# A change to a kernel

A Trainium2 kernel in Tile for eight cores. Each change is traced through the code before it is run; then its result is given, and at the end why.

## The inputs

From the reference program:

~~~python
D_MODEL = 2048
BATCH = 1
SEQ = 256
DEPTH = 1
N_HEADS = 8
HEAD_DIM = 128
N_KV_HEADS = 2
ATTN_WIDTH = N_HEADS * HEAD_DIM
KV_WIDTH = N_KV_HEADS * HEAD_DIM
IDX_HEADS = 16
IDX_DIM = 64
TOPK_MAX = 256
Q_BLOCK = 128
N_BUCKETS = 32
MAX_DISTANCE = 128
POOL_WINDOWS = (2, 4, 8, 16)
N_POOL_GROUPS = 4
POOL_WIDTH = 1024
POOL_GROUP = POOL_WIDTH // N_POOL_GROUPS
PEER_HEADS = 8
PEER_KEYS = 128
PEER_QDIM = 256
PEER_TOPK = 16
N_EXPERTS = PEER_KEYS * PEER_KEYS
PEER_CHUNK = 128
EPS = 1e-6
NEG = -1e30
SPLITS = (ATTN_WIDTH, KV_WIDTH, KV_WIDTH, IDX_HEADS * IDX_DIM, IDX_DIM, IDX_HEADS, POOL_WIDTH, D_MODEL, D_MODEL)
IN_WIDTH = sum(SPLITS)
kernel_name = 'hybrid_dsa_pool_peer_block'
_drawn_inputs = setup_float32
def setup_float32(seed: int = 0) -> dict:
    key = jax.random.key(0)
    ks = jax.random.split(key, 20)
    f32 = jnp.float32
    nrm = lambda k, shape, s: jax.random.normal(k, shape, f32) * s
    return {
        'x': nrm(ks[0], (BATCH, SEQ, D_MODEL), 1.0),
        'c': nrm(ks[1], (BATCH, D_MODEL), 1.0),
        'w_ada': nrm(ks[2], (DEPTH, D_MODEL, 6 * D_MODEL), 0.5 * D_MODEL ** -0.5),
        'b_ada': nrm(ks[3], (DEPTH, 6 * D_MODEL), 0.01),
        'g_norm1': 1.0 + nrm(ks[4], (DEPTH, D_MODEL), 0.05),
        'g_norm2': 1.0 + nrm(ks[5], (DEPTH, D_MODEL), 0.05),
        'w_in': nrm(ks[6], (DEPTH, D_MODEL, IN_WIDTH), D_MODEL ** -0.5),
        'g_q': 1.0 + nrm(ks[7], (DEPTH, HEAD_DIM), 0.05),
        'g_k': 1.0 + nrm(ks[8], (DEPTH, HEAD_DIM), 0.05),
        'rel_bias': nrm(ks[9], (N_BUCKETS, N_HEADS), 0.5),
        'pool_w': nrm(ks[10], (DEPTH, N_POOL_GROUPS, POOL_GROUP, POOL_GROUP), POOL_GROUP ** -0.5),
        'pool_scale': 1.0 + nrm(ks[11], (DEPTH, POOL_WIDTH), 0.05),
        'w_attn_br': nrm(ks[12], (DEPTH, ATTN_WIDTH, D_MODEL), ATTN_WIDTH ** -0.5),
        'w_pool_br': nrm(ks[13], (DEPTH, POOL_WIDTH, D_MODEL), POOL_WIDTH ** -0.5),
        'w_out': nrm(ks[14], (DEPTH, D_MODEL, D_MODEL), D_MODEL ** -0.5),
        'w_peer_q': nrm(ks[15], (DEPTH, D_MODEL, PEER_HEADS * PEER_QDIM), D_MODEL ** -0.5),
        'peer_keys': nrm(ks[16], (DEPTH, PEER_HEADS, 2, PEER_KEYS, PEER_QDIM // 2), (PEER_QDIM // 2) ** -0.5),
        'peer_u': nrm(ks[17], (DEPTH, N_EXPERTS, D_MODEL), D_MODEL ** -0.5),
        'peer_v': nrm(ks[18], (DEPTH, N_EXPERTS, D_MODEL), PEER_HEADS ** -0.5),
    }
def setup_float32(seed=0):
    import zlib
    import numpy as np
    out = dict(_drawn_inputs(seed))
    spreads = {}
    factors = {'b_ada': 5.24,
     'g_norm1': 4.403,
     'g_norm2': 15.885,
     'g_q': 8.0,
     'g_k': 8.0,
     'rel_bias': 3.022,
     'pool_scale': 6.214}
    for name, (base, spread) in spreads.items():
        noise = np.random.default_rng([zlib.crc32(name.encode()), seed]).standard_normal(out[name].shape)
        drawn = base * np.exp(spread * noise) if base else spread * noise
        out[name] = __import__('jax').numpy.asarray(drawn.astype(out[name].dtype))
    for name, factor in factors.items():
        out[name] = (out[name] * factor).astype(out[name].dtype)
    return out
def setup_inputs():
    return {k: jnp.asarray(v).astype(jnp.bfloat16) for k, v in setup_float32(0).items()}
~~~

## The kernel

This version passes the check below. Parts that the changes do not touch are left out, as marked.

~~~python
import math
import ml_dtypes
import numpy as np
import concourse.bass as bass
from concourse import mybir
F32 = mybir.dt.float32
BF16 = mybir.dt.bfloat16
U32 = mybir.dt.uint32
ALU = mybir.AluOpType
ACTF = mybir.ActivationFunctionType
AX = mybir.AxisListType
GROUPS = [list(range(8))]
EPS = 1e-6
ZP = 272
DEPTH = 4
def input_shard_spec():
    c = ("core_a", "core_b", "hbm")
    return {
        "w_attn_br": (None, None, c),
        "w_pool_br": (None, None, c),
        "w_out": (None, None, c),
        "w_peer_q": (None, None, c),
# ... lines 23 to 29 left out
def _bucket(dist):
    n = np.maximum(dist, 0)
    nf = np.maximum(n, 1).astype(np.float32)
    large = 16 + (np.log(nf / np.float32(16)) / math.log(8) * 16).astype(np.int32)
    return np.where(n < 16, n, np.minimum(large, 31))
# ... lines 35 to 53 left out
def kernel(tc, ins, outs):
# ... lines 55 to 63 left out
    toep_d = nc.dram_tensor("toep_scratch", [1, 512], BF16)
    pid = nc.sync.partition_id()
    vpid = nc.vector.partition_id()
    apid = nc.scalar.partition_id()
    from contextlib import ExitStack, nullcontext
    with ExitStack() as es:
        P = es.enter_context(tc.tile_pool(name="persist", bufs=1))
        W = es.enter_context(tc.tile_pool(name="work", bufs=2))
        PS = es.enter_context(tc.tile_pool(name="ps", bufs=3, space=bass.MemoryType.PSUM))
        FI = es.enter_context(tc.tile_pool(name="fi", bufs=2, space=bass.MemoryType.PSUM))
        TU = es.enter_context(tc.tile_pool(name="tu", bufs=2, space=bass.MemoryType.PSUM))
        TR = es.enter_context(tc.tile_pool(name="tr", bufs=1, space=bass.MemoryType.PSUM))
        def mmt():
            return PS.tile([128, 512], F32, name="mm", tag="mm")
        def fit():
            return FI.tile([128, 512], F32, name="fi", tag="fi")
        def p(name, shape, dt=F32):
            return P.tile(shape, dt, name=name)
        def f256(name, shape=(128, 256)):
            return W.tile(list(shape), F32, name=name, tag="f256", bufs=7)
        def g256(name, shape=(128, 256)):
            return W.tile(list(shape), F32, name=name, tag="g256", bufs=3)
        R = es.enter_context(tc.tile_pool(name="overlay", bufs=1))
        sizes = {F32: 4, BF16: 2, U32: 4}
        mid = [92672]
        def ov(off, name, shape, dt=F32, bufs=1):
            return R.tile(shape, dt, name=name, offset=off, bufs=bufs)
        def md(name, shape, dt=F32):
            n = int(np.prod(shape[1:])) * sizes[dt]
            t = ov(mid[0], name, shape, dt)
            mid[0] += -(-n // 32) * 32
            assert mid[0] <= 119296, mid[0]
            return t
        def after(d, op):
            tc.add_manual_dep(
                d.ins, op.ins.name,
                mybir.DependencyInfo(mybir.DependencyClass.Sync, mybir.DependencyReason.DATA),
                reason="behind an exchange",
            )
        bulkq = []
        def bulk(out, in_):
            with tc.issue_after(bulkq[-1].ins) if bulkq else nullcontext():
                d = nc.sync.dma_start(out=out, in_=in_)
            if len(bulkq) >= DEPTH:
                tc.add_manual_dep(
                    d.ins, bulkq[-DEPTH].ins.name,
                    mybir.DependencyInfo(mybir.DependencyClass.Sync, mybir.DependencyReason.DATA),
                    reason="bounded load queue",
                )
            bulkq.append(d)
        def bulk_j(dst, src, n=4):
            m = dst.shape[1] // n
            for i in range(n):
                bulk(dst[:, i * m : i * m + m, :], src[:, i * m : i * m + m, :])
        m1_all = p("m1_all", [128, 8, 4])
        EB = 143872
# ... lines 120 to 129 left out
        ) as cc:
            sems = iter(cc.sems)
            def bcast(dst, src, **kw):
                s = next(sems)
                n0 = len(nc.cur_bb.bb.instructions)
                inc = cc.remote_dma_broadcast_einops(dst, src, remote_sem=s, **kw)
                trig = nc.cur_bb.bb.instructions[-1]
                assert len(nc.cur_bb.bb.instructions) > n0
                cc.wait_inc(s, inc, acquire=[dst])
                return trig
            c_sb = p("c_sb", [128, 16], BF16)
            nc.sync.dma_start(out=c_sb[:], in_=ins["c"][0].rearrange("(p j) -> p j", j=16))
            x_nat = ov(68096, "x_nat", [128, 2, 2048], BF16)
            for t in range(2):
# ... lines 144 to 151 left out
            ones = p("ones", [128, 128])
            nc.vector.memset(ones[:], 1.0)
            epsc = p("epsc", [128, 1])
            nc.vector.memset(epsc[:], EPS)
            ioti = W.tile([128, 128], mybir.dt.int32, name="ioti", tag="sw")
            nc.gpsimd.iota(ioti[:], pattern=[[1, 128]], base=0, channel_multiplier=0)
            iot8 = p("iot8", [128, 128, 8], BF16)
            nc.gpsimd.tensor_copy(iot8[:], ioti[:].unsqueeze(2).to_broadcast([128, 128, 8]))
            wada = ins["w_ada"][0].rearrange("(p j) c -> p j c", j=16)
            def load_ada(m, t):
                bulk_j(t, wada[:, :, bass.ds(pid * 256 + 2048 * m, 256)])
                return t
            def ada_buf(i):
                return ov(76288 + 8192 * (i % 2), f"ada{i}", [128, 16, 256], BF16)
            oh = p("oh", [32, 512], BF16)
            nc.gpsimd.dma_start(out=oh[:], in_=onehot_d[:, :])
            relb = p("relb", [32, 1], BF16)
            with nc.allow_non_contiguous_dma(reason="one column"):
                nc.gpsimd.dma_start(out=relb[:], in_=ins["rel_bias"][:, :])
            prow = p("prow", [128, 128], BF16)
            nc.vector.memset(prow[:], 0.0)
            bada = ins["b_ada"][0].rearrange("(m c) -> m c", m=6)
            for h in range(2):
                nc.sync.dma_start(out=prow[h * 6 : h * 6 + 6, :], in_=bada[:, bass.ds(pid * 256 + 128 * h, 128)])
            nc.gpsimd.dma_start(out=prow[12:28, :], in_=ins["g_norm1"][0].rearrange("(j p) -> j p", p=128))
            nc.gpsimd.dma_start(out=prow[30:31, :], in_=ins["pool_scale"][:, :])
            nc.gpsimd.dma_start(out=prow[31:32, :], in_=ins["g_q"][:, :])
            nc.gpsimd.dma_start(out=prow[32:33, :], in_=ins["g_k"][:, :])
            nc.sync.dma_start(
                out=prow[28:30, :], in_=ins["g_norm2"][0].rearrange("(j p) -> j p", p=128)[bass.ds(pid * 2, 2), :]
            )
            adas = {0: load_ada(0, ada_buf(0)), 1: load_ada(1, ada_buf(1))}
            win = ins["w_in"][0].rearrange("(j p) c -> p j c", p=128)
            wi = ov(16384, "wi", [128, 16, 208], BF16)
            bulk(wi[:, :, 128:208], win[:, :, 2560:2640])
            bulk_j(wi[:, :, 0:128], win[:, :, bass.ds(pid * 128 + 1536, 128)])
            n_m1 = len(bulkq) - 2
            pair = p("pair", [128, 2])
            nc.sync.dma_start(out=pair[64:80, :], in_=pair_d[bass.ds(pid, 1), :, :].rearrange("o p c -> (o p) c"))
            wq = ov(23040, "wq", [128, 16, 256], BF16)
            wv = ov(31232, "wv", [128, 16, 256], BF16)
            bulk_j(wq[:, :, 128:256], win[:, :, bass.ds((pid // 4) * 128 + 1024, 128)])
            bulk_j(wv[:, :, 0:128], win[:, :, bass.ds((pid // 4) * 128 + 1280, 128)])
            bulk_j(wq[:, :, 0:128], win[:, :, bass.ds(pid * 128, 128)])
            bulk_j(wv[:, :, 128:256], win[:, :, bass.ds(pid * 128 + 2640, 128)])
            with tc.issue_after(bulkq[-1].ins):
                pw = p("pw", [128, 2, 128], BF16)
                nc.sync.dma_start(out=pw[:], in_=ins["pool_w"][0, 0].rearrange("(t p) e -> p t e", p=128))
                cau = p("cau", [64, 128])
                for hf in range(2):
                    for t in range(2):
                        nc.sync.dma_start(
                            out=cau[hf * 32 + t * 16 : hf * 32 + t * 16 + 16, :],
                            in_=causal_d[bass.ds(pid * 16 + 128 * t, 16), hf * 128 : hf * 128 + 128],
                        )
                sel = p("sel", [128, 2, 96])
                nc.sync.dma_start(out=sel[:], in_=sel_d[:, :].rearrange("p (t q) -> p t q", t=2))
                band = md("band", [128, 2, 256])
                nc.sync.dma_start(out=band[:], in_=band_d[bass.ds(pid, 1), :, :].rearrange("o (t p) c -> p (o t) c", p=128))
            uview = ins["peer_u"][0].rearrange("(b p) d -> p b d", p=128)
            uns = {}
            def load_u(b):
                uns[b] = W.tile([128, 2048], BF16, name="un", tag="un", bufs=4)
                for i in range(2):
                    bulk(uns[b][:, i * 1024 : i * 1024 + 1024], uview[:, b, i * 1024 : i * 1024 + 1024])
            wg = ov(43520, "wg", [128, 16, 512], BF16)
            bulk_j(wg[:, :, 0:256], win[:, :, bass.ds(pid * 256 + 3664, 256)])
            bulk_j(wg[:, :, 256:512], win[:, :, bass.ds(pid * 256 + 5712, 256)])
            wab = ov(119296, "wab", [128, 8, 256], BF16)
            wpb = ov(123392, "wpb", [128, 8, 256], BF16)
            wo = ov(127488, "wo", [128, 16, 256], BF16)
            wpq = ov(135680, "wpq", [128, 16, 256], BF16)
            bulk_j(wpb, ins["w_pool_br"][0].rearrange("(k p) c -> p k c", p=128), 2)
            bulk_j(wab, ins["w_attn_br"][0].rearrange("(k p) c -> p k c", p=128), 2)
            bulk_j(wo, ins["w_out"][0].rearrange("(k p) c -> p k c", p=128))
            n_mk = len(bulkq) - 4
            adas[2] = load_ada(2, ada_buf(2))
            adas[4] = load_ada(4, ov(16384, "ada4", [128, 16, 256], BF16))
            adas[3] = load_ada(3, ov(24576, "ada3", [128, 16, 256], BF16))
            kn = p("kn", [128, 2, 128], BF16)
            bulk(kn, ins["peer_keys"][0, 0].rearrange("t n d -> n t d"))
            bulk_j(wpq, ins["w_peer_q"][0].rearrange("(k p) c -> p k c", p=128))
            for b in range(3):
                load_u(b)
            n_z = len(bulkq) - 6
            cf = p("cf", [128, 16])
            cf_act = nc.scalar.activation(cf[:], c_sb[:], ACTF.Silu)
            warm = p("warm", [128, 1])
            with tc.issue_after(cf_act.ins):
                nc.scalar.activation(warm[:], ones[:, 0:1], ACTF.Sqrt)
            cs = p("cs", [128, 16, 2], BF16)
            nc.vector.tensor_copy(cs[:, :, 0], cf[:])
            nc.vector.tensor_sub(cs[:, :, 1], cf[:], cs[:, :, 0])
            mod = p("mod", [128, 12])
            lastmm = [None]
            def ada_part(ms, ps):
                for m in ms:
                    for h in range(2):
                        o = (h * 6 + m) * 2
                        for j in range(16):
                            lastmm[0] = nc.tensor.matmul(
                                ps[:, o : o + 2], adas[m][:, j, h * 128 : h * 128 + 128], cs[:, j, :],
                                start=(j == 0), stop=(j == 15),
                            )
                lo, n = min(ms), len(ms)
                psv = ps[:, 0:24].rearrange("p (h m u) -> p h m u", h=2, m=6)[:, :, lo : lo + n, :]
                dst = mod[:].rearrange("p (h m) -> p h m", h=2)[:, :, lo : lo + n]
                bb = pt[:, 0:12].rearrange("p (h m) -> p h m", h=2)[:, :, lo : lo + n]
                tmp = W.tile([128, 2, n], F32, name="adat", tag="adat")
                nc.vector.tensor_tensor(tmp[:], bb, psv[:, :, :, 0], ALU.add)
                nc.vector.tensor_add(dst, tmp[:], psv[:, :, :, 1])
            junk = ov(59904, "junk", [128, 2048], BF16)
            ssx = p("ssx", [128, 3])
            junk2 = ov(64000, "junk2", [128, 2048], BF16)
            nc.scalar.activation(junk[:], x_nat[:, 0, :], ACTF.Square, accum_out=ssx[:, 0:1])
            nc.vector.tensor_tensor_reduce(
                junk2[:, 0:1024], x_nat[:, 1, 0:1024], x_nat[:, 1, 0:1024], 1.0, 0.0, ALU.mult, ALU.add,
                accum_out=ssx[:, 1:2],
            )
            nc.scalar.activation(junk2[:, 1024:2048], x_nat[:, 1, 1024:2048], ACTF.Square, accum_out=ssx[:, 2:3])
            nc.vector.tensor_add(ssx[:, 1:2], ssx[:, 1:2], ssx[:, 2:3])
            rst = p("rst", [128, 2])
            nc.vector.tensor_scalar(rst[:], ssx[:, 0:2], 1.0 / 2048, EPS, ALU.mult, ALU.add)
            nc.scalar.activation(rst[:], rst[:], ACTF.Sqrt)
            nc.vector.reciprocal(rst[:], rst[:])
            rbp = mmt()
            for t in range(2):
                dg = W.tile([128, 128], F32, name="dg", tag="dg")
# ... lines 280 to 283 left out
            pt_ps = TR.tile([128, 128], BF16, name="trp", tag="tr")
# ... lines 285 to 295 left out
            trow = W.tile([1, 512], BF16, name="trow", tag="eq", bufs=1)
# ... lines 297 to 299 left out
            def keep_warm(anchor, n):
                ps = fit()
                with tc.issue_after(anchor.ins):
                    for i in range(n):
                        nc.tensor.matmul(ps[:], identb[:], iot8[:, 0:64, :], start=True, stop=True)
# ... lines 305 to 320 left out
            for h in range(2):
                am = W.tile([128, 1], F32, name="am", tag="am")
                am_op = nc.vector.tensor_tensor(am[:], a1ps[h][:, 0:1], pt[:, h * 6 + 1 : h * 6 + 2], ALU.add)
                m1_copy = nc.vector.tensor_tensor(m1[:, 2 * h + 1 : 2 * h + 2], a1ps[h][:, 1:2], am[:], ALU.add)
            after(bulkq[n_m1], am_op)
            m1_trig = bcast(m1_all[:], m1[:], repeat="R p f -> S p R f")
            bias = md("bias", [128, 2, 256], BF16)
# ... lines 328 to 334 left out
            for j0 in range(0, 16, 4):
                tp = TU.tile([128, 4, 256], BF16, name="trx", tag="tu")
                with tc.issue_after(ada_last.ins if j0 > 8 else ada0_last.ins) if j0 >= 8 else nullcontext():
                    for j in range(4):
                        for t in range(2):
# ... lines 340 to 342 left out
                            )
                with tc.issue_after(m1_copy.ins) if j0 >= 8 else nullcontext():
                    nc.vector.tensor_tensor(
                        xh[:, j0 : j0 + 4, :], tp[:], rb[:].unsqueeze(1).to_broadcast([128, 4, 256]), ALU.mult
# ... lines 347 to 355 left out
            for j in range(16):
# ... lines 357 to 359 left out
                t32 = f256("t32")
                eng = nc.gpsimd if j % 2 else nc.vector
                t32_last = eng.tensor_scalar(t32[:], xh[:, j, :], a1[:, j : j + 1], sh1[:, j : j + 1], ALU.mult, ALU.add)
                nc.vector.tensor_sub(hl[:, j, :], t32[:], hh[:, j, :])
# ... lines 364 to 366 left out
            for i in range(16 + lag):
                for src, j in ((hh, i), (hl, i - lag)):
                    if 0 <= j < 16:
                        f, l = src is hh and j == 0, src is hl and j == 15
                        with tc.issue_after(prev.ins) if prev else nullcontext():
                            nc.tensor.matmul(ik_ps[0:80, 0:256], wi[:, j, 128:208], src[:, j, :], start=f, stop=l)
                            idx_last = nc.tensor.matmul(iq_ps[:, 0:256], wi[:, j, 0:128], src[:, j, :], start=f, stop=l)
# ... lines 374 to 380 left out
            iw_ps = TR.tile([128, 2, 2], F32, name="iwp", tag="tr")
# ... lines 382 to 401 left out
            def emit_u(b, anchor, split=True, act_after=None):
                ut_b = ov(4096 * b, f"uT{b}", [128, 16, 128], BF16)
                for half in range(2):
                    tp = TU.tile([128, 8, 128], BF16, name="tru", tag="tu")
                    with tc.issue_after(anchor.ins):
                        for k in range(8):
                            kk = half * 8 + k
                            last = nc.tensor.transpose(tp[:, k, :], uns[b][:, kk * 128 : kk * 128 + 128], identb[:])
                    dst = ut_b[:, half * 8 : half * 8 + 8, :]
                    if half and split:
                        nc.vector.tensor_copy(dst, tp[:])
                    else:
                        with tc.issue_after(act_after.ins) if act_after else nullcontext():
                            nc.scalar.copy(dst, tp[:])
                uT[b] = ut_b
                return last
            uT = {}
            def colmajor(wt, c0, srcs):
                ps = fit()
                n = len(srcs) * 16
                i = 0
                for j in range(16):
                    for src in srcs:
                        lastmm[0] = nc.tensor.matmul(
                            ps[:, 0:256], wt[:, j, c0 : c0 + 128], src[:, j, :], start=(i == 0), stop=(i == n - 1)
                        )
                        i += 1
                return ps
            rn_act = [None]
            norm_mm = [None]
            def head_norm(ps, n, i, name, nps, anchor=None, act_anchor=None):
                raw = md(f"{name}r", [128, n])
                gcol = p(f"gcol{i}", [128, 1])
                nc.vector.tensor_scalar_mul(gcol[:], pt[:, 31 + i : 32 + i], 1.0 if i else 128 ** -0.5)
                nc.scalar.activation(raw[:], ps[:, 0:n], ACTF.Copy, scale=gcol[:])
                sq = g256("sq")
                nc.scalar.activation(sq[:, 0:n], ps[:, 0:n], ACTF.Square)
                with tc.issue_after(anchor.ins) if anchor else nullcontext():
                    norm_mm[0] = nc.tensor.matmul(nps[:, 0:n], ones[:], sq[:, 0:n], start=True, stop=True)
                rn = g256("rn")
                with tc.issue_after(act_anchor.ins) if act_anchor else nullcontext():
                    rn_act[0] = nc.scalar.activation(
                        rn[:, 0:n], nps[:, 0:n], ACTF.Abs_reciprocal_sqrt, bias=epsc[:], scale=1.0 / 128
# ... lines 445 to 469 left out
            def select_matmuls(anchor):
                for i in range(4):
                    hf, t = i // 2, i % 2
                    with tc.issue_after(anchor.ins):
                        last = nc.tensor.matmul(
                            sc_ps[0:64, 0:128], sel[:, t, 32 - 32 * hf : 96 - 32 * hf],
                            sc_all[:, t, hf * 128 : hf * 128 + 128], start=(i == 0), stop=(i == 3),
                        )
                return last
            q_ps = fit()
            q_half = None
            for i in range(32):
                src, j = (hh, hl)[i % 2], i // 2
                with tc.issue_after((q_half or kv_last).ins) if i in (0, 16) else nullcontext():
                    q_last = nc.tensor.matmul(
                        q_ps[:, 0:256], wq[:, j, 0:128], src[:, j, :], start=(i == 0), stop=(i == 31)
# ... lines 486 to 492 left out
            def pool_part(t):
                ps = fit()
                for j in range(16):
                    last = nc.tensor.matmul(
                        ps[:, 0:128], hh[:, j, t * 128 : t * 128 + 128], wv[:, j, 128:256],
                        start=(j == 0), stop=(j == 15),
                    )
                plf_ps.append(ps)
                return last
            with tc.issue_after(q_last.ins):
# ... lines 503 to 515 left out
            tpx = TU.tile([128, 2, 256], BF16, name="trxo", tag="tu")
# ... lines 517 to 526 left out
            for i in range(8):
                nc.vector.max(m8[:, i, :], cur[:])
                if i < 7:
                    nxt = W.tile([64, 128], F32, name="scw", tag="f256", bufs=7)
                    mr_op = nc.vector.match_replace(nxt[:], m8[:, i, :], cur[:], -3.0e38)
                    cur = nxt
            after(bulkq[n_mk], mr_op)
            both = p("both", [32, 64])
            thr0 = p("thr0", [32, 1])
# ... lines 536 to 560 left out
            def gate(i, anchor, act_after=None):
                with tc.issue_after(anchor.ins):
                    ps = colmajor(wg, i * 128, (hh,))
                gate_last.append(lastmm[0])
                with tc.issue_after(act_after.ins) if act_after else nullcontext():
                    gate_act[0] = nc.scalar.activation(sg[:, i, :], ps[:, 0:256], ACTF.Tanh, scale=0.5)
            v_sb = md("v_sb", [128, 2, 128], BF16)
            tpv = TR.tile([128, 2, 128], BF16, name="trv", tag="tr")
# ... lines 569 to 582 left out
            for t in range(2):
                ps = lps[t]
                lg = f256("lg")
                mx = W.tile([128, 1], F32, name="mx", tag="mx")
# ... lines 587 to 593 left out
                sm = W.tile([128, 1], F32, name="sm", tag="sm")
                pe_act = nc.scalar.activation(pe[:], lg[:], ACTF.Exp, bias=mx[:], accum_out=sm[:])
                pes.append((pe, sm))
            gate(0, lg_last, pe_act)
            gate(1, gate_last[0], pe_act)
            pTs = md("pTs", [128, 2, 256], BF16)
            for t in range(2):
                pe, sm = pes[t]
                nc.vector.reciprocal(sm[:], sm[:])
                pb = W.tile([128, 256], BF16, name="pb", tag="pb")
                nc.vector.tensor_scalar_mul(pb[:], pe[:], sm[:])
                tp = TR.tile([128, 2, 128], BF16, name="trp2", tag="tr")
# ... lines 606 to 644 left out
        ) as cc:
# ... lines 646 to 648 left out
            for dh in range(2):
# ... lines 650 to 653 left out
                        ps[:, 0:256], wpb[:, k, dh * 128 : dh * 128 + 128], pl_all[:, k, :], start=(k == 0), stop=(k == 7)
                    )
                t1 = f256("t1m")
                nc.vector.scalar_tensor_tensor(t1[:], sg[:, 2 + dh, :], 1.0, ps[:, 0:256], ALU.add, ALU.mult)
                t1s.append(t1)
            for dh in range(2):
                ps = mmt()
                for k in range(8):
                    y_last = nc.tensor.matmul(
                        ps[:, 0:256], wab[:, k, dh * 128 : dh * 128 + 128], o_all[:, k, :], start=(k == 0), stop=(k == 7)
                    )
                t2 = f256("t2m")
                nc.vector.scalar_tensor_tensor(t2[:], sg[:, dh, :], 1.0, ps[:, 0:256], ALU.add, ALU.mult)
                mg_add = nc.vector.tensor_add(mg[:, dh, :], t2[:], t1s[dh][:])
                mg_trig = bcast(mg_all[:, dh], mg[:, dh, :], repeat="R p t -> S p R t")
            with tc.issue_after(y_last.ins):
                ada_part([2], fit())
                ada_part([4], fit())
            keep_warm(lastmm[0], 6)
            gth = p("gth", [128, 2])
            nc.vector.tensor_scalar_mul(gth[:], modv[:, :, 2], 0.5)
            x1 = ov(EB, "x1", [128, 2, 256])
            zh = ov(EB + 11264, "zh", [128, 2, ZP], BF16)
            sqs = []
            a2 = p("a2", [128, 2])
            nc.vector.scalar_tensor_tensor(a2[:], modv[:, :, 4], 1.0, pt[:, 28:30], ALU.add, ALU.mult)
            wps = [mmt(), mmt()]
            def wo_part(h, dh):
                for k in range(8):
                    last = nc.tensor.matmul(
                        wps[h][:, 0:256], wo[:, k * 2 + dh, h * 128 : h * 128 + 128], mg_all[:, dh, k, :],
                        start=(dh + k == 0), stop=(dh * 8 + k == 15),
                    )
                return last
            wo_last = wo_part(0, 0)
            with tc.issue_after(wo_last.ins):
                wo_last = wo_part(1, 0)
            with tc.issue_after(wo_last.ins):
                ada_part([3], fit())
            with tc.issue_after(mg_add.ins):
                nc.vector.memset(zh[:, :, 256:ZP], 0.0)
                nc.vector.tensor_copy(zh[:, :, 256], modv[:, :, 3])
            wo_last = lastmm[0]
            for h in range(2):
                with tc.issue_after(wo_last.ins):
                    wo_last = wo_part(h, 1)
                ps = wps[h]
                nc.vector.scalar_tensor_tensor(
                    x1[:, h, :], ps[:, 0:256], gth[:, h : h + 1], xo[:, h, :], ALU.mult, ALU.add
                )
                nc.scalar.activation(zh[:, h, 0:256], x1[:, h, :], ACTF.Copy, scale=a2[:, h : h + 1])
                bcast(zh_all[:, h], zh[:, h, :], repeat="R p t -> S p R t")
                sq = f256("sq2")
                sq_act = nc.scalar.activation(sq[:], x1[:, h, :], ACTF.Square)
                sqs.append(sq)
            ss_ps = mmt()
            for h in range(2):
                nc.tensor.matmul(ss_ps[0:1, 0:256], ones[:, 0:1], sqs[h][:], start=(h == 0), stop=(h == 1))
            ss_snd = ov(EB + 9728, "ss_snd", [1, 256])
            after(bulkq[n_z], sq_act)
            nc.vector.tensor_copy(ss_snd[:], ss_ps[0:1, 0:256])
            bcast(ss_all[:], ss_snd[:], repeat="R p t -> S (R p) t")
            pqT = ov(EB + 3072, "pqT", [128, 2, 256])
            with tc.issue_after(sq_act.ins):
                nc.scalar.activation(warm[:], epsc[:], ACTF.Abs_reciprocal_sqrt)
            kT = p("kT", [128, 2, 128])
            tpk = TU.tile([128, 2, 128], BF16, name="trk", tag="tu")
            with tc.issue_after(wo_last.ins):
                for i in range(2):
                    nc.tensor.transpose(tpk[:, i, :], kn[:, i, :], identb[:])
            with tc.issue_after(sq_act.ins):
                nc.scalar.copy(kT[:], tpk[:])
            x1_ps = fit()
            for t in range(2):
                for h in range(2):
                  with tc.issue_after(wo_last.ins):
                    nc.tensor.transpose(
                        x1_ps[:, t * 256 + h * 128 : t * 256 + h * 128 + 128], x1[:, h, t * 128 : t * 128 + 128], ident
                    )
            x1t = ov(EB + 5120, "x1t", [128, 2, 256])
            nc.scalar.copy(x1t[:], x1_ps[:].rearrange("p (t c) -> p t c", t=2))
            pps = [mmt(), mmt()]
            def pq_part(h, i):
                for r in range(8):
                    last = nc.tensor.matmul(
                        pps[i][:, 0:257], wpq[:, r * 2 + h, i * 128 : i * 128 + 128], zh_all[:, h, r, 0:257],
                        start=(h + r == 0), stop=(h * 8 + r == 15),
                    )
                return last
            pq_part(0, 0)
            pq_part(0, 1)
            pq_last = pq_part(1, 0)
            r2_ps = fit()
            r2_mm = nc.tensor.matmul(r2_ps[:, 0:256], ones[0:8, :], ss_all[:], start=True, stop=True)
            r2 = ov(EB + 8704, "r2", [128, 256])
            nc.scalar.activation(r2[:], r2_ps[:, 0:256], ACTF.Abs_reciprocal_sqrt, bias=epsc[:], scale=1.0 / 2048)
            with tc.issue_after(r2_mm.ins):
                pq_last = pq_part(1, 1)
            for i in range(2):
                ps = pps[i]
                nc.vector.tensor_tensor(pqT[:, i, :], ps[:, 0:256], r2[:], ALU.mult)
                bc = W.tile([128, 1], F32, name="bc", tag="bc")
                nc.vector.tensor_copy(bc[:], ps[:, 256:257])
                nc.vector.tensor_scalar_add(pqT[:, i, :], pqT[:, i, :], bc[:])
            ls_snd = ov(EB + 7168, "ls_snd", [16, 3, 256], BF16)
            for t in range(2):
                ps = mmt()
                for i in range(2):
                    nc.tensor.matmul(
                        ps[:, i * 128 : i * 128 + 128], pqT[:, i, t * 128 : t * 128 + 128], kT[:, i, :],
                        start=True, stop=True,
                    )
                sb = f256("sub", [128, 2, 128])
                nc.scalar.copy(sb[:], ps[:, 0:256].rearrange("p (i n) -> p i n", i=2))
                v16 = W.tile([128, 2, 16], F32, name="v16", tag="v16")
                i16 = W.tile([128, 2, 16], U32, name="i16", tag="i16")
                s2s = []
                for i in range(2):
                    nc.vector.max(v16[:, i, 0:8], sb[:, i, :])
                for i in range(2):
                    s2 = W.tile([128, 128], F32, name="sw", tag="sw")
                    nc.vector.match_replace(s2[:], v16[:, i, 0:8], sb[:, i, :], -3.0e38)
                    s2s.append(s2)
                for i in range(2):
                    nc.vector.max(v16[:, i, 8:16], s2s[i][:])
# ... lines 779 to 788 left out
                b16 = W.tile([128, 16], F32, name="b16", tag="b16")
                p16 = W.tile([128, 16], U32, name="p16", tag="p16")
# ... lines 791 to 796 left out
                ab = W.tile([128, 2, 16], U32, name="ab", tag="ab")
                nc.vector.tensor_scalar(ab[:, 0, :], p16[:], 4, None, ALU.logical_shift_right)
                nc.vector.tensor_scalar(ab[:, 1, :], p16[:], 15, None, ALU.bitwise_and)
                abf = W.tile([128, 2, 16], F32, name="abf", tag="abf")
                nc.vector.tensor_copy(abf[:], ab[:])
                i16f = W.tile([128, 2, 16], F32, name="i16f", tag="i16f")
                nc.vector.tensor_copy(i16f[:], i16[:])
                lst = W.tile([128, 3, 16], BF16, name="lst", tag="lst")
                eq = W.tile([128, 2, 16, 16], F32, name="eq", tag="eq", bufs=1)
                nc.vector.tensor_tensor(
                    eq[:], abf[:].unsqueeze(3).to_broadcast([128, 2, 16, 16]), iota16[:], ALU.is_equal
                )
                nc.vector.tensor_tensor(
                    eq[:], eq[:], i16f[:].unsqueeze(2).to_broadcast([128, 2, 16, 16]), ALU.mult
                )
                with nc.allow_low_precision(reason="whole numbers below 128"):
                    nc.vector.reduce_sum(lst[:, 0:2, :], eq[:], axis=AX.X)
                nb = W.tile([128, 1], F32, name="nb", tag="nb")
                nc.vector.tensor_scalar_mul(nb[:], b16[:, 0:1], -1.0)
                ge = W.tile([128, 16], F32, name="ge", tag="ge")
                gs = W.tile([128, 1], F32, name="gs", tag="gs")
                nc.scalar.activation(ge[:], b16[:], ACTF.Exp, bias=nb[:], accum_out=gs[:])
                nc.vector.reciprocal(gs[:], gs[:])
                nc.vector.tensor_scalar_mul(lst[:, 2, :], ge[:], gs[:])
                tp = TR.tile([16, 3, 128], BF16, name="trl", tag="tr")
                for i in range(3):
                    nc.tensor.transpose(tp[:, i, :], lst[:, i, :], identb[:])
                nc.vector.tensor_copy(ls_snd[:, :, t * 128 : t * 128 + 128], tp[:])
            bcast(ls_all[:], ls_snd[:], rearrange="R k l (S t) -> S (R k) l t")
        g_all = ov(119296, "g_all", [128, 8, 16, 32], BF16)
        pieces = ((0, 0, 256), (1, 0, 128), (1, 128, 64), (1, 192, 64))
        po_red = [
            ov((127488, 131584, 133632, 134656)[i], f"po_red{i}", [128, 8, n], BF16)
            for i, (h, t0, n) in enumerate(pieces)
        ]
        out_all = [
            ov((135680, 139776, 141824, 143872)[i], f"out_all{i}", [min(n, 128), -(-n // 128), 8, 128], BF16)
            for i, (h, t0, n) in enumerate(pieces)
        ]
        with tc.collective(
            replica_groups=GROUPS, sems=9, shared_outs=[g_all[:]] + [t[:] for t in po_red] + [t[:] for t in out_all]
        ) as cc:
            sems = iter(cc.sems)
            g_snd = ov(100864, "g_snd", [128, 8, 16, 32], BF16)
            for t0 in range(0, 32, 8):
                A1 = ov(109056, "A1", [128, 128, 8], BF16, bufs=2)
                A2 = ov(113152, "A2", [128, 128, 8], BF16, bufs=2)
                def lrow(l):
                    return ls_all[:, l, t0 : t0 + 8].unsqueeze(1).to_broadcast([128, 128, 8])
                nc.vector.tensor_tensor(A2[:], iot8[:], lrow(1), ALU.is_equal)
                nc.vector.tensor_tensor(A1[:], iot8[:], lrow(0), ALU.is_equal)
                nc.vector.tensor_tensor(A1[:], A1[:], lrow(2), ALU.mult)
                for u in range(2):
                    ps = fit()
                    for t in range(4):
                        nc.tensor.matmul(
                            ps[:, t * 128 : t * 128 + 128], A2[:, :, u * 4 + t], A1[:, :, u * 4 + t],
                            start=True, stop=True,
                        )
                    nc.scalar.copy(
                        g_snd[:].rearrange("p s i t -> p (s i) t")[:, :, t0 + u * 4 : t0 + u * 4 + 4],
                        ps[:].rearrange("p (t n) -> p n t", t=4),
                    )
            bcast(g_all[:], g_snd[:], rearrange="R p S i t -> S p R i t")
            aT = ov(92672, "aT", [128, 16, 256], BF16)
            vview = ins["peer_v"][0].rearrange("(b p) d -> p b d", p=128)
            vb = {}
            order = (12, 13, 0, 1, 2, 3, 4, 5, 6, 7, 8, 9, 10, 14, 15, 11)
            def load_v(b):
                off = 4096 * b if b < 12 else 74240 + 4096 * (b - 12)
                vb[b] = ov(off, f"v{b}", [128, 8, 2, 128], BF16)
                bulk(vb[b][:].rearrange("p r h c -> p (r h c)"), vview[:, b, :])
            for b in range(3, 7):
                load_u(b)
            for b in range(4):
                emit_u(b, pq_last, split=b < 3)
            uT_mm = []
            for b in range(16):
                if b >= 1 and b + 3 < 16:
                    emit_u(b + 3, uT_mm[-1], split=False)
                if 1 <= b <= 9:
                    load_u(b + 6)
                if b == 3:
                    adas[5] = load_ada(5, ov(82944, "ada5", [128, 16, 256], BF16))
                elif b > 3:
                    load_v(order[b - 4])
                if b == 8:
                    with tc.issue_after(uT_mm[-1].ins):
                        ada_part([5], fit())
                    uT_mm.append(lastmm[0])
                ps = mmt()
                with tc.issue_after(uT_mm[-1].ins) if uT_mm else nullcontext():
                    for h in range(2):
                        for r in range(8):
                            um = nc.tensor.matmul(
                                ps[:, 0:257], uT[b][:, r * 2 + h, :], zh_all[:, h, r, 0:257],
                                start=(h + r == 0), stop=(h * 8 + r == 15),
                            )
                uT_mm.append(um)
                ub = W.tile([128, 1], F32, name="ub", tag="ub")
                nc.vector.tensor_copy(ub[:], ps[:, 256:257])
                ut = g256("ut")
                nc.vector.tensor_tensor(ut[:], ps[:, 0:256], r2[:], ALU.mult)
                nc.scalar.activation(aT[:, b, :], ut[:], ACTF.Gelu, bias=ub[:])
            for k in range(12, 16):
                load_v(order[k])
            gt_ps = fit()
            for h in range(2):
                dg = W.tile([128, 128], F32, name="dg2", tag="dg")
                nc.vector.tensor_scalar_mul(dg[:], ident, modv[:, h, 5:6])
                nc.tensor.matmul(gt_ps[:, h * 128 : h * 128 + 128], ones[:], dg[:], start=True, stop=True)
            gtb = ov(118272, "gtb", [128, 256])
            nc.scalar.copy(gtb[:], gt_ps[:, 0:256])
            for b in order:
                nc.vector.tensor_mul(
                    aT[:, b, :].rearrange("p (r t) -> p r t", r=8), aT[:, b, :].rearrange("p (r t) -> p r t", r=8),
                    g_all[:, :, b, :],
                )
            last_piece = len(pieces) - 1
            def finish_piece(i, tree):
                h, t0, n = pieces[i]
                tok, nt = min(n, 128), -(-n // 128)
                o_fin = ov((117248, 117760, 118016, 108032)[i], f"o_fin{i}", [tok, nt, 128], BF16)
                for t in range(nt):
                    fps = FI.tile([tok, 128], F32, name="fin", tag="fi")
                    with tc.issue_after(vmm.ins):
                        if tree is not None:
                            last = nc.tensor.transpose(fps[:], tree[:, 0, t * 128 : t * 128 + tok], ident)
                        else:
                            for r in range(8):
                                last = nc.tensor.matmul(
                                    fps[:], po_red[i][:, r, :], identb[:], start=(r == 0), stop=(r == 7)
                                )
                    p0, tt = (t0 + t * 128) % 128, (t0 + t * 128) // 128
                    tmp = f256("fint", [128, 128])
                    nc.vector.tensor_tensor(tmp[0:tok, :], fps[:], gtb[0:tok, h * 128 : h * 128 + 128], ALU.mult)
                    nc.vector.tensor_add(
                        o_fin[:, t, :], tmp[0:tok, :], x1t[p0 : p0 + tok, tt, h * 128 : h * 128 + 128]
                    )
                bcast(out_all[i][:], o_fin[:], repeat="R p t c -> S p t R c")
                for t in range(nt):
                    lo = t0 + t * 128
                    nc.sync.dma_start(
                        out=out[0][lo : lo + tok, :].rearrange("p (r h c) -> p r h c", r=8, h=2)[:, :, h, :],
                        in_=out_all[i][:, t, :, :],
                    )
                return last
            trees = {}
            def sum_tree(i):
                n, tree = pieces[i][2], po_red[i]
                for m in (4, 2, 1):
                    nxt = ov(100864 + {4: 0, 2: 4096, 1: 6144}[m], f"sum{m}_{i}", [128, m, n])
                    nc.vector.tensor_tensor(nxt[:], tree[:, 0:m, :], tree[:, m : 2 * m, :], ALU.add)
                    tree = nxt
                trees[i] = tree
            due = {(2, 1): 0, (3, 1): 1, (3, 6): 2}
            anchor = None
            for i, (h, t0, n) in enumerate(pieces):
                snd = ov((109056, 113152, 115200, 116224)[i], f"po_snd{i}", [128, 8, n], BF16)
                for r in range(8):
                    if (i, r) in due:
                        anchor = finish_piece(due[i, r], trees[due[i, r]])
                        if due[i, r] + 1 < last_piece:
                            sum_tree(due[i, r] + 1)
                    ps = mmt()
                    with tc.issue_after(anchor.ins) if anchor else nullcontext():
                        for q, b in enumerate(order):
                            vmm = nc.tensor.matmul(
                                ps[:, 0:n], vb[b][:, r, h, :], aT[:, b, t0 : t0 + n], start=(q == 0), stop=(q == 15)
                            )
                    anchor = vmm
                    if r % 2 and (i == 0 or i == last_piece):
                        nc.vector.tensor_copy(snd[:, r, :], ps[:, 0:n])
                    else:
                        nc.scalar.copy(snd[:, r, :], ps[:, 0:n])
                bcast(po_red[i][:], snd[:], rearrange="R p S t -> S p R t")
                if i == 0:
                    sum_tree(0)
            finish_piece(last_piece, None)
~~~

## The check

Each version is built for the chip and then run in the instruction-level simulator with its race detector on. The run must end, and the outputs must be finite and agree with the reference within bounds. A version can fail by a data race, a semaphore race, a deadlock, NaN or inf, wrong values, a read of memory that it has not written, or a refusal by the build. The simulator fills memory that was never written with NaN and refuses most reads of bytes that still belong to an earlier tile. Tile gives a tile its slot at its first write; tiles of one tag take their slots in the order in which the code first writes them, while other ready work may be reordered; a deadlock over slots is found when the kernel is built.

## Change 1, to the kernel above

~~~diff
--- before.py
+++ after.py
@@ -211,7 +211,10 @@
             uview = ins["peer_u"][0].rearrange("(b p) d -> p b d", p=128)
             uns = {}
             def load_u(b):
-                uns[b] = W.tile([128, 2048], BF16, name="un", tag="un", bufs=4)
+                if b in (4, 5):
+                    uns[b] = ov(100864 + 4096 * (b - 4), f"un{b}", [128, 2048], BF16)
+                else:
+                    uns[b] = W.tile([128, 2048], BF16, name="un", tag="un", bufs=4)
                 for i in range(2):
                     bulk(uns[b][:, i * 1024 : i * 1024 + 1024], uview[:, b, i * 1024 : i * 1024 + 1024])
             wg = ov(43520, "wg", [128, 16, 512], BF16)
@@ -713,6 +716,8 @@
             after(bulkq[n_z], sq_act)
             nc.vector.tensor_copy(ss_snd[:], ss_ps[0:1, 0:256])
             bcast(ss_all[:], ss_snd[:], repeat="R p t -> S (R p) t")
+            for b in range(3, 6):
+                load_u(b)
             pqT = ov(EB + 3072, "pqT", [128, 2, 256])
             with tc.issue_after(sq_act.ins):
                 nc.scalar.activation(warm[:], epsc[:], ACTF.Abs_reciprocal_sqrt)
@@ -866,8 +871,7 @@
                 off = 4096 * b if b < 12 else 74240 + 4096 * (b - 12)
                 vb[b] = ov(off, f"v{b}", [128, 8, 2, 128], BF16)
                 bulk(vb[b][:].rearrange("p r h c -> p (r h c)"), vview[:, b, :])
-            for b in range(3, 7):
-                load_u(b)
+            load_u(6)
             for b in range(4):
                 emit_u(b, pq_last, split=b < 3)
             uT_mm = []
@@ -876,11 +880,11 @@
                     emit_u(b + 3, uT_mm[-1], split=False)
                 if 1 <= b <= 9:
                     load_u(b + 6)
-                if b == 3:
+                if b == 1:
                     adas[5] = load_ada(5, ov(82944, "ada5", [128, 16, 256], BF16))
-                elif b > 3:
+                if b > 3:
                     load_v(order[b - 4])
-                if b == 8:
+                if b == 5:
                     with tc.issue_after(uT_mm[-1].ins):
                         ada_part([5], fit())
                     uT_mm.append(lastmm[0])
@@ -936,12 +940,15 @@
                 bcast(out_all[i][:], o_fin[:], repeat="R p t c -> S p t R c")
                 for t in range(nt):
                     lo = t0 + t * 128
-                    nc.sync.dma_start(
+                    d = nc.sync.dma_start(
                         out=out[0][lo : lo + tok, :].rearrange("p (r h c) -> p r h c", r=8, h=2)[:, :, h, :],
                         in_=out_all[i][:, t, :, :],
                     )
+                    if i == 1:
+                        held.append(d)
                 return last
             trees = {}
+            held = []
             def sum_tree(i):
                 n, tree = pieces[i][2], po_red[i]
                 for m in (4, 2, 1):
@@ -949,15 +956,15 @@
                     nc.vector.tensor_tensor(nxt[:], tree[:, 0:m, :], tree[:, m : 2 * m, :], ALU.add)
                     tree = nxt
                 trees[i] = tree
-            due = {(2, 1): 0, (3, 1): 1, (3, 6): 2}
+            due = {(1, 6): 0, (3, 0): 1, (3, 7): 2}
             anchor = None
             for i, (h, t0, n) in enumerate(pieces):
                 snd = ov((109056, 113152, 115200, 116224)[i], f"po_snd{i}", [128, 8, n], BF16)
                 for r in range(8):
                     if (i, r) in due:
                         anchor = finish_piece(due[i, r], trees[due[i, r]])
-                        if due[i, r] + 1 < last_piece:
-                            sum_tree(due[i, r] + 1)
+                        if due[i, r] == 1:
+                            sum_tree(2)
                     ps = mmt()
                     with tc.issue_after(anchor.ins) if anchor else nullcontext():
                         for q, b in enumerate(order):
@@ -966,10 +973,12 @@
                             )
                     anchor = vmm
                     if r % 2 and (i == 0 or i == last_piece):
-                        nc.vector.tensor_copy(snd[:, r, :], ps[:, 0:n])
+                        evac = nc.vector.tensor_copy(snd[:, r, :], ps[:, 0:n])
                     else:
                         nc.scalar.copy(snd[:, r, :], ps[:, 0:n])
                 bcast(po_red[i][:], snd[:], rearrange="R p S t -> S p R t")
-                if i == 0:
-                    sum_tree(0)
+                if i < 2:
+                    sum_tree(i)
+            for d in held:
+                after(d, evac)
             finish_piece(last_piece, None)
~~~

### Trace

1. Hunks in diff order.
 - `load_u`: blocks 4 and 5 move from tag `un` (4 slots) to overlay tiles at 100864 and 104960, 4096 bytes each.
 - After the `ss_snd` broadcast: loads 3, 4 and 5 join the bulk chain on the sync queue.
 - In the third collective only `load_u(6)` remains before the loop.
 - `ada5` loads at b=1 instead of 3; its `ada_part` runs at b=5 instead of 8, on a `fi` bank; `elif b > 3` becomes `if`.
 - `held` gathers piece 1's store.
 - `due` becomes (1,6), (3,0), (3,7); `sum_tree` is called at the end of pieces 0 and 1 and after `finish_piece(1)`.
 - `evac` names a vector copy; `after(d, evac)` adds a synchronizing edge.

2. Who loads each block, and where? `for b in range(3)` gives 0, 1, 2. The new site gives 3, 4, 5, and `load_u(6)` gives 6. In the loop b=1 loads 7, b=5 loads 11 and b=9 loads 15. All sixteen are covered once. Emission is `emit_u(0..3)`, then b=1 gives 4, b=2 gives 5 and b=12 gives 15. Every `uns[b]` name exists before its emit. `[128, 2048]` BF16 is 4096 bytes, so un4 ends at 104960 and un5 at 109056. `aT` is 16·256·2 = 8192 bytes from 92672 and ends exactly at 100864. A1 begins at 109056. Neither is touched.

3. Tag `un`: blocks 0, 1, 2, 3 fill four slots; 6 takes block 0's slot after `emit_u(0)`, and 7 takes block 1's. Those emits hang on `pq_last`, which needs `wpq` and `zh_all`. `wpq` precedes `load_u(0)` in the bulk chain, so the DEPTH=4 edges point backward only. `n_m1`, `n_mk` and `n_z` are fixed before the new loads, so `after(bulkq[n_z], sq_act)` still names the first half of block 0.

4. Does the load into 100864..109056 overwrite live data? Overlay slots there were `md` tiles (partly left out). Tile makes the first write wait for every accessor of an overlapping tile. None of the printed `md` readers depends on a bulk load issued after these. The old `g_snd` used the same bytes while `ls_all`, `zh_all` and `r2` were live, so those cannot lie there.

5. The sharp question: `g_snd` is `ov(100864, ..., [128, 8, 16, 32])`, 8192 bytes, the same bytes as un4 plus un5. In the code its first write, `nc.scalar.copy(g_snd...)`, stands before `emit_u(4)` and `emit_u(5)` read un4 and un5. Is it overwritten, or is there a cycle? The release of a tile depends on all its accessors, later-traced ones included, so the copy waits for the transposes of block 5. The kernel already has this shape: `ada4` at 16384 is loaded in the text before `wi`, at the same offset, is read by the index matmuls. That closes overwriting.

6. Now the cycle. The waiting chain is: `g_snd` copy ← transposes of block 5 ← `uT_mm[1]` ← `uT[1]`, `zh_all`, an `mm` bank. The `fi` banks: two g tiles may be filled, and the third waits on a scalar copy, hence on block 5. Do the transposes or u matmuls for b=0..2 need `fi`? `emit_u` takes tag `tu`, u matmuls take `mm`, results go through `ub`, `ut` (`g256`) and `aT`. None is `fi`. A1 and A2 have two buffers and may stall on vector, but `ub`, `ut` and block copies do not need them. So the stalled g instructions are not ready, and other ready work on PE, scalar and vector goes ahead. No edge runs from g back to the transposes of blocks 0..5.

7. What about `ada_part([5], fit())` at b=5? It is the ninth `fi` tile of this collective, after the eight g tiles. They need block 5, emitted at b=2 behind `uT_mm[1]`. The b=5 u matmuls stand behind `lastmm[0]`, and so behind the g tiles; those need only b≤2. The order is acyclic. With `ada_part` at b=5 and g's wait ending at b=2, the margin is real, though the g work is later than before.

8. `ada5` bytes: 82944..91136. At b=4 `load_v(12)` writes 74240..78336; b=5 writes block 13 at 78336..82432. Both end below 82944. v14 (82432..86528) and v15 come from `order[13]` and `order[14]`, loaded after the loop, behind the reads of `ada5`. `uT[15]` ends at 65536. `ada5`'s four DMAs precede `ada_part` in the text. `modv[:, h, 5:6]` is read at `gt_ps`, after b=5. b>3 still runs `load_v(order[b - 4])` once each: b=4 gives 12 and b=15 gives 9.

9. Trees. At the end of i=0 `sum_tree(0)` sets `trees[0]`; (1,6) reads it. At the end of i=1 `sum_tree(1)` runs; (3,0) reads `trees[1]`, then `sum_tree(2)`; (3,7) reads `trees[2]`. Every key is present. Is `sum1_0` (107008..108032) replaced early? `sum_tree(1)` writes 107008..107520 after `finish_piece(0)` is traced at (1,6), and `sum_tree(2)` follows `finish_piece(1)`. Readers precede writers. `o_fin3` at 108032 is clear of them.

10. Exchanges: g, po0, out0, po1, po2, out1, out2, po3, out3 make nine, matching `sems=9`; every core uses the same order. out0 now goes out before po1, but no earlier send depends on a later one.

11. `held`: `finish_piece(1)` appends one store (nt=1); `held` exists before the first call. `evac` last names i=3, r=7, since r is odd and i is `last_piece`. The store is traced before `evac`, a forward edge as in `after(bulkq[n_m1], am_op)`. Does `evac` need that store? It needs the (3,7) matmuls, behind `finish_piece(2)`, behind po2; none reads or reuses `out_all[1]`. The store simply sinks in the sync order. It still runs before the end, so the output is complete.

12. New operands: DMA into SBUF overlays, transposes of BF16 into BF16 `tu` tiles as before, all legal. Space does not grow.

13. Weighing: the riskiest access is `g_snd` over un4 and un5 with their reads later in the text. It is closed by the release on all accessors, and by `emit_u` using `tu` and the u matmuls `mm` rather than `fi`. What remains is a build deadlock, if a stalled copy were to hold back other scalar work. No step shows that, so the forecast is a pass.

Verdict before the run: it passes the check (chance of passing: 77 in 100).

### Result

The version passed the check.

## Why change 1 passed

A near version read memory that it had not written, or went out of bounds:

~~~text
concourse.bass_interp.WorkerFailure: Worker process crashed during simulation: 1 (exit code 1), 2 (exit code 1), 3 (exit code 1), 4 (exit code 1), 6 (exit code 1), 7 (exit code 1), 8 (exit code 1)
Worker 1 raised RuntimeError: Attempt to read data for sbuf tensor po_red1_1358 (id: 208) accessed memory that's potentially conflicting with
- wo_222 (line 90, id: 39)
(The other workers' errors are in this exception's `raised`, and on stderr.)
~~~

From that version to this one:

~~~diff
--- before.py
+++ after.py
@@ -964,6 +964,6 @@
                     if (i, r) in due:
                         anchor = finish_piece(due[i, r], trees[due[i, r]])
-                        if due[i, r] + 1 < last_piece:
-                            sum_tree(due[i, r] + 1)
+                        if due[i, r] == 1:
+                            sum_tree(2)
                     ps = mmt()
                     with tc.issue_after(anchor.ins) if anchor else nullcontext():
@@ -978,6 +978,6 @@
                         nc.scalar.copy(snd[:, r, :], ps[:, 0:n])
                 bcast(po_red[i][:], snd[:], rearrange="R p S t -> S p R t")
-                if i == 0:
-                    sum_tree(0)
+                if i < 2:
+                    sum_tree(i)
             for d in held:
                 after(d, evac)
~~~

The near version shows one place where this change could have broken. With `due = {(1, 6): 0, ...}` it still ran `sum_tree(due[i, r] + 1)` after `finish_piece(0)`, so `sum_tree(1)` stood inside piece 1 at r = 6. `bcast(po_red[i][:], snd[:], ...)` for i = 1 comes only after r = 7. In code order `po_red[1]` was therefore read before any write.

`po_red1` occupies 131584 to 133632, inside `wo` (127488 to 135680). Those bytes still belonged to `wo`, and the message names that pair: `po_red1` against `wo`.

Here `if i < 2: sum_tree(i)` follows the broadcast of the same piece. Only `sum_tree(2)` remains at a due point, (3, 0), after piece 2's broadcast. In the kernel before the change, (2, 1) placed `sum_tree(1)` after piece 1's broadcast, which protected it. The rule, that a tile must be written in code order before it is read, rests on the message and on the check, which refuses most reads of bytes that still belong to an earlier tile.

The other exposed place is `g_snd` over un4 and un5. Its first write comes before their reads in the text. The run shows that it is ordered and that Tile found no cycle. Likely the release over all accessors does it, as with `ada4` over `wi`.

On a chip. No chip run of this version is shown, and a pass in the simulator leaves that open.

The trace in hindsight. The forecast rested mainly on steps 5 to 7 (`g_snd` over un4 and un5). Recounted: 100864 to 109056 for the two blocks, eight g tiles before `ada_part([5], fit())`, nine sends for `sems=9`.

Step 9 lists the right order of trees and checks that keys exist and sum buffers are not replaced early. It does not check that `po_red[1]` is written before `sum_tree(1)` reads it, the place where the near version failed.

Step 4's claim about where `ls_all` and `zh_all` lie is an inference, because the lines that allocate them are left out. The result settles the doubt about a build deadlock in step 13 and, for the simulator only, the store held behind `evac` in step 11.

To carry over. When a change moves a consumer such as a finishing step earlier in a loop, check every read attached to it against the code position of that tile's first write, above all where the tile overlays an older one.
